# A change to a kernel

A Trainium2 kernel in Tile. Each change is traced through the code before it is run; then its result is given, and at the end why.

## The inputs

From the reference program:

~~~python
D_MODEL = 1024
BATCH = 1
SEQ = 1024
DEPTH = 1
DEC_BATCH = 8
DEC_SEQ = 16
PAST_LEN = 2048
CHUNK = 64
HEAD_DIM = 64
H_A = 8
H_B = 8
W_A = H_A * HEAD_DIM
W_B = H_B * HEAD_DIM
BAND_CHUNKS = 8
BAND_PAST = BAND_CHUNKS * CHUNK
BAND_LEN = BAND_PAST + CHUNK
MAX_REL = 128
Q_BLOCK = 128
PLE_DIM = 256
PEER_HEADS = 8
PEER_DK = 128
N_KEYS = 128
N_EXPERTS = N_KEYS * N_KEYS
PEER_TOPK = 16
PEER_TOKEN_BLOCK = 256
RMS_EPS = 1e-6
FORGET_BIAS_INIT = 3.0
IN_W = 3 * W_A + H_A + 3 * W_B + 2 * D_MODEL
IN_SPLITS = [int(s) for s in np.cumsum([W_A, W_A, W_A, H_A, W_B, W_B, W_B, D_MODEL])]
kernel_name = "fox_chunkband_peer_streaming_encoder"
~~~

The reference program's inputs, by name, type and shape:

~~~text
x_prompt: float32 [1, 1024, 1024]
x_sample: float32 [8, 16, 1024]
cache_a_k: float32 [1, 8, 2048, 8, 64]
cache_a_v: float32 [1, 8, 2048, 8, 64]
cache_a_logf: float32 [1, 8, 2048, 8]
cache_b_k: float32 [1, 8, 512, 8, 64]
cache_b_v: float32 [1, 8, 512, 8, 64]
p_prompt: float32 [1, 1, 1024, 256]
p_sample: float32 [1, 8, 16, 256]
g_mix: float32 [1, 1024]
w_in: float32 [1, 1024, 5128]
b_f: float32 [1, 8]
qn_a: float32 [1, 64]
kn_a: float32 [1, 64]
qn_b: float32 [1, 64]
kn_b: float32 [1, 64]
rel_bias_b: float32 [1, 8, 257]
w_up_a: float32 [1, 512, 1024]
w_up_b: float32 [1, 512, 1024]
w_out: float32 [1, 1024, 1024]
g_ffn: float32 [1, 1024]
peer_wq: float32 [1, 1024, 1024]
peer_subkeys: float32 [1, 8, 2, 128, 64]
peer_u: float32 [1, 16384, 1024]
peer_v: float32 [1, 16384, 1024]
g_ple: float32 [1, 1024]
w_ple_gate: float32 [1, 1024, 1024]
w_ple_proj: float32 [1, 256, 1024]
~~~

## The kernel

This version passes the check below. Parts that the changes do not touch are left out, as marked.

~~~python
# ... lines 1 to 5 stand in the diff
from concourse.masks import make_identity
F32 = mybir.dt.float32
F32R = mybir.dt.float32r
BF = mybir.dt.bfloat16
I32 = mybir.dt.int32
U32 = mybir.dt.uint32
AF = mybir.ActivationFunctionType
OP = mybir.AluOpType
AX = mybir.AxisListType
PSUM = bass.MemoryType.PSUM
P = 128
D = 1024
NT = 9
# ... lines 19 to 45 stand in the diff
        return stack.enter_context(tc.tile_pool(name=name, bufs=bufs, reuse_waits="tile", **kw))
    const = pool(top, "const")
    dram = pool(top, "dram", space=bass.MemoryType.DRAM)
    psb = psz = pss = None
    wide = [0]
    def psum(stack, nb, ns, w):
        nonlocal psb, psz, pss
        psb = pool(stack, f"psb{w}", nb, space=PSUM)
        psz = pool(stack, f"psz{w}", 2, space=PSUM)
        pss = pool(stack, f"pss{w}", ns, space=PSUM)
        wide[0] = w
    def sbank(name):
        return pss.tile([P, wide[0]], F32, tag="s2", name=name)
    small = pool(top, "small", SM)
    gat = steps = None
# ... lines 61 to 72 left out
    m_diag = const.tile([P, P], BF, name="m_diag")
    m_corner = const.tile([P, 64], BF, name="m_corner")
    nc.vector.memset(m_corner[0:64, :], 0.0)
    nc.vector.memset(m_corner[64:128, :], BIG)
    m_new = [const.tile([P, P], BF, name=f"m_new{s}") for s in range(2)]
    m_blk = [const.tile([P, P], BF, name=f"m_blk{s}") for s in range(2)]
    sel_p = const.tile([P, 8, P], F32R, name="sel_p")
# ... lines 80 to 83 left out
    def const_loads():
        nc.sync.dma_start(qn, I["qn"])
        nc.vector.tensor_scalar(qn, qn, -0.125, None, op0=OP.mult)
        nc.sync.dma_start(kn, I["kn"].rearrange("(o a) c -> o a c", o=1).broadcast_to([P, 2, P]))
        nc.sync.dma_start(bfv, I["b_f"].rearrange("(o a) -> o a", o=1).broadcast_to([P, 8]))
        nc.sync.dma_start(rb0, I["rb0"].rearrange("(o a) -> o a", o=1).broadcast_to([P, 8]))
# ... lines 90 to 92 left out
    fr = ExitStack()
    act = pool(fr, "act")
    wst = whl = lo_eng = None
    wmax = [512]
    def wpools(stack, name, w, ns, nh):
        nonlocal wst, whl
        wmax[0] = w
        wst = pool(stack, f"wst{name}", ns)
        whl = pool(stack, f"whl{name}", nh)
    carry = act.tile([40, 1], F32, name="carry")
# ... lines 103 to 123 stand in the diff
            a, b_, c, d_ = (mk[:, P * k:P * k + P] for k in range(4))
            a3, b3, c3, d3 = (x.rearrange("p (b j) -> p b j", j=16) for x in (a, b_, c, d_))
            keep(b3, z3, [[-32, 8], [0, 16]], BIG, 128 * s, 1)
            keep(b3, b3, [[32, 8], [0, 16]], BIG, 31 - 128 * s, -1)
            nc.vector.tensor_copy(m_blk[s], b_)
            keep(a3, b3, [[-32, 8], [-1, 16]], BIG, 128 * s, 1)
            keep(c3, z3, [[-32, 8], [-1, 16]], BIG, 128 * s - 16, 1)
            keep(d3, z3, [[32, 8], [0, 16]], BIG, 15 - 128 * s, -1)
# ... lines 132 to 145 stand in the diff
            for t, off in ((t1, 0), (t2, 64)):
                for u in range(2):
                    for s in range(2):
                        v = t[:, 2 * u + s, :].rearrange("p (b h i) -> p b h i", b=4, h=2)
                        o4 = one[:, 0:P].rearrange("p (b h i) -> p b h i", b=4, h=2)
                        base = off + 32 * s + 2 * (2 * q + u)
                        keep(v, o4, [[-8, 4], [-1, 2], [0, 16]], 0.0, -base, 1)
                        keep(v, v, [[8, 4], [1, 2], [0, 16]], 0.0, base, -1)
            nc.vector.tensor_tensor(sel_s[:, 4 * q:4 * q + 4, :], t1, t2, op=OP.add)
        return sel_s
    def wload(src, nk, w, name, extra=None, eng=None):
        out = []
        tot = w + (8 if extra is not None else 0)
        for k0 in range(0, nk, 2):
            n = min(2, nk - k0)
            st = wst.tile([P, 2, wmax[0]], F32, tag="st", name=f"{name}s{k0}")
            nc.sync.dma_start(st[:, 0:n, 0:w], src[:, k0:k0 + n, :])
            if extra is not None:
                nc.sync.dma_start(st[:, 0:n, w:tot], extra[:, k0:k0 + n, :])
            hi = whl.tile([P, 2, wmax[0]], F32R, tag="hi", name=f"{name}h{k0}")
            lo = whl.tile([P, 2, wmax[0]], F32R, tag="lo", name=f"{name}l{k0}")
            nc.scalar.copy(hi[:, 0:n, 0:tot], st[:, 0:n, 0:tot])
            (eng or lo_eng).tensor_tensor(lo[:, 0:n, 0:tot], st[:, 0:n, 0:tot], hi[:, 0:n, 0:tot].bitcast(F32), op=OP.subtract)
            for j in range(n):
                out.append((hi[:, j, 0:tot], lo[:, j, 0:tot]))
        return out
    def mm3(out, lh, ll, ws, a=0, b=None, first=True, last=True):
        nk = len(ws)
        for k, (wh, wl) in enumerate(ws):
            nc.tensor.matmul(out, lh[:, k, :], wh[:, a:b], start=first and k == 0, stop=False)
            nc.tensor.matmul(out, lh[:, k, :], wl[:, a:b], start=False, stop=False)
            nc.tensor.matmul(out, ll[:, k, :], wh[:, a:b], start=False, stop=last and k == nk - 1)
    def rstd_of(ss, n, w, name):
        r = small.tile([P, 8], F32, tag="rstd", name=f"{name}r")
        nc.vector.tensor_scalar(r[:, 0:w], ss, 1.0 / n, EPS, op0=OP.mult, op1=OP.add)
        nc.gpsimd.tensor_tensor(r[:, 0:w], r[:, 0:w], half[:, 0:w], op=OP.pow)
        return r[:, 0:w]
    def transposed(aT, row, s0, name, scale=None):
        aTh, aTl = aT
        for q in range(2):
# ... lines 186 to 189 left out
            oh = aTh[:, 4 * q:4 * q + 4, s0:s0 + P]
            ol = aTl[:, 4 * q:4 * q + 4, s0:s0 + P]
            if scale is None:
# ... lines 193 to 197 left out
    def norm_phase(g, tiles, aT):
        rs = ExitStack()
        row = pool(rs, f"row{g}", 2, **({"side": "right"} if g == 0 else {}))
        xs = []
        for t in tiles:
            xs.append(row.tile([P, D], F32, tag="x", name=f"x{t}", bufs=len(tiles) if g == 0 else 2))
            nc.sync.dma_start(xs[-1], I["x"][t * P:(t + 1) * P, :])
            if len(xs) == 1:
                gm = row.tile([P, D], F32, name=f"gm{g}", bufs=1)
                nc.sync.dma_start(gm, I["gv"][0:1, :].broadcast_to([P, D]))
        if g == 0:
            const_loads()
        for n, t in enumerate(tiles):
            x = xs[n]
            sq = row.tile([P, D], F32, tag="sq", name=f"sq{t}")
            ss = small.tile([P, 8], F32, tag="ss", name=f"ss{t}")
            nc.scalar.activation(sq, x, AF.Square, accum_out=ss[:, 0:1])
            r = rstd_of(ss[:, 0:1], D, 1, f"n1{t}")
            nc.vector.scalar_tensor_tensor(sq, x, r, gm, op0=OP.mult, op1=OP.mult)
            transposed(aT, sq, n * P, f"n1{t}")
        rs.close()
    def attention_phase(g, tiles, aT, yT):
        st = ExitStack()
        nts = len(tiles)
        aTh, aTl = aT
        npr = max([t + 1 for t in tiles if t != TS] + [0])
        slot = {t: t for t in range(npr)}
        slot[TS] = npr
        WK = npr * P
        pmax[0] = WK
        wpools(st, f"u{g}", 392, 2, NH[g])
        at = pool(st, f"at{g}", 2)
# ... lines 230 to 242 stand in the diff
            if hi > 0:
                lo = 0 if br == 0 else max(0, hi - 4)
                if lo < hi:
                    nc.sync.dma_start(kT[:, lo * P:hi * P], kT_d[u, :, lo * P:hi * P])
                    nc.sync.dma_start(vU[:, lo:hi, :], v_d[u, :, lo:hi, :])
            Dn = None
            if br == 1:
                Dn = at.tile([P, 2, 256], F32, tag="Dn", name=f"Dn{g}{u}")
                nc.sync.dma_start(Dn, I["biasP"][u - 4])
                for h in range(2):
# ... lines 253 to 255 left out
                    nc.vector.memset(Dn[0:64, h, 192:256], BIG)
            return ws, kT, vU, Dn
        def project(u, n, t, ws, kT, vU, Dn):
            br = u // 4
            nm = f"{g}{u}{t}"
            z = zbank(f"z{nm}")
            w = 392 if u == UNITS[0] else 384
# ... lines 263 to 269 stand in the diff
            r = rstd_of(ss[:, 0:4], 64, 4, f"kq{nm}")
            nc.vector.tensor_tensor(kq.rearrange("p (h c) -> p h c", h=4), z[:, 0:256].rearrange("p (h c) -> p h c", h=4),
                                    r.unsqueeze(2).broadcast_to([P, 4, 64]), op=OP.mult)
            nc.vector.tensor_tensor(kq[:, 0:P], kq[:, 0:P], kn[:, br, :], op=OP.mult)
            vt = vU[:, slot[t], :]
            nc.scalar.copy(vt, z[:, 256:384])
            if br == 0:
                rows = slice(t * P, (t + 1) * P)
                ko, vo, cu = O["kA"], O["vA"], u
            elif t >= 4:
                rows = slice((t - 4) * P, (t - 3) * P)
                ko, vo, cu = O["kB"], O["vB"], u - 4
            else:
                ko = None
            if ko is not None:
                nc.sync.dma_start(ko[rows, cu * P:(cu + 1) * P], kq[:, 0:P])
                nc.sync.dma_start(vo[rows, cu * P:(cu + 1) * P], vt)
# ... lines 287 to 293 stand in the diff
                nc.scalar.copy(kTs, tp[:, 0:P])
                q4 = qp.rearrange("p a c -> p (a c)").rearrange("p (b h i) -> p b h i", b=8, h=2)
                for h in range(2):
                    s = slice(64 * h, 64 * h + 64)
                    nc.scalar.activation(q4[s, :, h, :], tp[s, P:2 * P].rearrange("p (b i) -> p b i", i=16),
                                         AF.Copy, scale=qn[s, br:br + 1])
                pending.append(decode(u, br, qp, kTs, vU[:, slot[TS], :], n, at, dec, yT))
            else:
                nc.scalar.copy(kT[:, t * P:(t + 1) * P], tp[:, 0:P])
                for h in range(2):
                    s = slice(64 * h, 64 * h + 64)
                    nc.scalar.activation(qp[s, h, :], tp[s, P:2 * P], AF.Copy, scale=qn[s, br:br + 1])
                if g < len(GROUPS) - 1:
                    nc.sync.dma_start(kT_d[u, :, t * P:(t + 1) * P], kT[:, t * P:(t + 1) * P])
                    nc.sync.dma_start(v_d[u, :, t, :], vt)
                pending.append([lambda: prompt(g, u, br, t, n, qp, kT, vU, Dn, at, yT)])
        def order(p):
            if TS not in tiles:
# ... lines 312 to 319 stand in the diff
            pending.clear()
            for n, t in enumerate(tiles):
                project(u, n, t, *unit)
                if u != UNITS[0]:
                    for f in last[n]:
                        f()
            last = order(list(pending))
            if u == UNITS[0]:
                logf(g, tiles, fl, at, dec)
        for l in last:
            for f in l:
                f()
        return st
    def logf(g, tiles, fl, at, dec):
        n = len(tiles)
        a = fl.rearrange("p n h -> p (n h)")
        w = n * 8
        l = [at.tile([P, 40], F32, name=f"lg{g}{i}", bufs=1) for i in range(6)]
# ... lines 338 to 340 left out
        nc.vector.tensor_scalar(w_, u_, 1.0, None, op0=OP.add)
        nc.vector.tensor_scalar(d_, w_, -1.0, None, op0=OP.add)
        nc.scalar.activation(w_, w_, AF.Ln)
        nc.vector.tensor_scalar(e_, d_, 0.0, None, op0=OP.is_equal)
        nc.vector.tensor_tensor(d_, d_, e_, op=OP.add)
# ... lines 346 to 349 left out
        nc.vector.tensor_tensor(t_, t_, e_, op=OP.add)
        nc.vector.tensor_scalar(w_, a, 0.0, None, op0=OP.min)
        l40 = at.tile([P, n, 40], F32, name=f"l40{g}", bufs=1)
# ... lines 353 to 357 left out
        lT = at.tile([P, pmax[0] // P, P], F32, tag="pT", name=f"lT{g}", bufs=PB[pmax[0] > 512]) if pmax[0] // P >= n else None
        lT = at.tile([P, n, P], F32, name=f"lT{g}", bufs=1) if lT is None else lT
        lT = lT[0:40, 0:n, :]
        for i, t in enumerate(tiles):
# ... lines 362 to 364 left out
        for i, t in enumerate(tiles):
            nc.sync.dma_start(O["lf"][:, t * P:(t + 1) * P], lT[0:8, i, :])
        pt = [t for t in tiles if t != TS]
        if pt:
            i0 = tiles.index(pt[0])
            c0, c1 = pt[0] * P, (pt[-1] + 1) * P
            if c0 == 0:
                nc.vector.memset(cP.bitcast(F32), 0.0)
            c32 = at.tile([P, pmax[0]], F32, tag="p", name=f"c32{g}", bufs=PB[pmax[0] > 512])[0:40, 0:c1 - c0]
# ... lines 374 to 380 stand in the diff
        if TS in tiles:
            i = tiles.index(TS)
            nc.sync.dma_start(lf_d, lT[0:8, i, :])
            cs = dec.tile([P, 2176], F32, tag="N", name="cs")
            for q in range(2):
                nc.sync.dma_start(cs[64 * q:64 * q + 64, 0:2048], I["lfA"])
                nc.sync.dma_start(cs[64 * q:64 * q + 64, 2048:2064], lf_d.rearrange("h (b i) -> b h i", i=16))
            nc.vector.tensor_tensor_scan(cs[:, 0:2064], ones.broadcast_to([P, 2064]), cs[:, 0:2064], 0.0, op0=OP.mult, op1=OP.add)
            cS = dec.tile([P, 2064], F32R, name="cS", bufs=1)
# ... lines 390 to 393 left out
    def softmax_rows(N, n, nmin, at, name):
        p = at.tile([P, pmax[0]], F32, tag="p", name=f"p{name}", bufs=PB[pmax[0] > 512])
# ... lines 396 to 400 left out
    def prompt(g, u, br, t, n, qp, kT, vU, Dn, at, yT):
        nm = f"{g}{u}{t}"
        nk = t + 1 if br == 0 else min(t, 4) + 1
        k0 = t + 1 - nk
        W = nk * P
        po = bank(f"po{nm}")
        both = W <= 512 and wide[0] == 1024
        for h in range(2):
# ... lines 409 to 411 left out
            for c0 in range(0, W, 512):
                c1 = min(W, c0 + 512)
                last = c1 == W
                rhs = kT[:, k0 * P + c0:k0 * P + c1]
                if br == 0:
                    nc.tensor.matmul(N[:, c0:c1], qp[:, h, :], rhs, start=True, stop=False)
                    nc.tensor.matmul(N[:, c0:c1], sel_p[:, 2 * u + h, :], cP[:, c0:c1], start=False, stop=not last)
                    if last:
                        nc.tensor.matmul(N[:, W - P:W], ident_b, m_diag, start=False, stop=True)
                else:
                    corner = nk == 5 and c0 == 0
                    nc.tensor.matmul(N[:, c0:c1], qp[:, h, :], rhs, start=True, stop=not corner)
# ... lines 424 to 426 left out
            if br == 0:
                nc.vector.tensor_reduce(mn[:, 0:1], N[:, 0:W], axis=AX.X, op=OP.min)
                m = mn[:, 0:1]
            else:
# ... lines 431 to 433 left out
                nc.vector.tensor_tensor_reduce(N[:, W - v:W], N[:, W - v:W], Dn[:, h, 256 - v:256], 1.0,
                                               mn[:, 0:1] if W > v else 3.0e38, OP.add, OP.min, mn[:, 1:2])
                m = mn[:, 1:2]
            p = softmax_rows(N[:, 0:W], W, m, at, f"{nm}{h}")
            pT = at.tile([P, pmax[0] // P, P], F32, tag="pT", name=f"pT{nm}{h}", bufs=PB[pmax[0] > 512])
# ... lines 439 to 447 left out
        nc.scalar.copy(yT[:, u, n * P:(n + 1) * P], po[:, 0:P])
    def decode(u, br, qp, kTs, vU, n, at, dec, yT):
        uu = u % 4
        L = 2048 if br == 0 else 512
        nj = L // P
        nk = nj + 1
        W = L + P
        q3 = qp.rearrange("p a c -> p (a c)").rearrange("p (b q) -> p b q", b=8)
        state = {}
        def scores(s):
# ... lines 458 to 479 left out
            for q in range(nch + 1):
                w = 512 if q < nch else P
                ps = sbank(f"S{nm}{q}")[:, 0:w]
                if br == 0:
# ... lines 484 to 487 left out
                    nc.tensor.matmul(ps, decode.sel[:, 2 * uu + s, :], rc, start=True, stop=False)
                if q == nch:
                    nc.tensor.matmul(ps, ident_b, (m_new if br == 0 else m_blk)[s], start=br == 1, stop=False)
                for b4 in range(4):
                    rhs = kc[b4][q] if q < nch else kTs
                    nc.tensor.matmul(ps[32 * b4:32 * b4 + 32, :], q3[:, 4 * s + b4, :], rhs,
                                     start=br == 1 and q < nch, stop=True)
                if br == 0:
# ... lines 496 to 505 left out
            if br == 0:
                nc.vector.tensor_reduce(mn[:, 6:7], mn[:, 0:nch + 1], axis=AX.X, op=OP.min)
            sm = small.tile([P, 2], F32, tag="smd", name=f"sm{nm}", bufs=3)
            nc.scalar.activation(N[:, 0:W], N[:, 0:W], AF.Exp, bias=mn[:, 6:7] if br == 0 else mn[:, 0:1],
# ... lines 510 to 512 left out
        def outputs(s):
            nm = f"d{u}{s}"
            N, sm = state[s]
            pT = dec.tile([P, 17, P], F32, tag="pT", name=f"pT{nm}", bufs=1)
# ... lines 517 to 523 left out
            for j0 in range(0, nk, 4):
                vcs = []
                for b4 in range(4):
# ... lines 527 to 529 left out
                    vc = dec.tile([P, 4, P], F32, tag="kc", name=f"vc{nm}{b4}{j0}", bufs=KC)
                    nc.sync.dma_start(vc, I["vA" if br == 0 else "vB"][4 * s + b4, uu, :, j0:j0 + 4, :])
# ... lines 532 to 537 left out
            ob = dec.tile([P, P], F32, tag="ob", name=f"ob{nm}")
# ... lines 539 to 541 left out
            for h in range(2):
                src = yd[64 * h:64 * h + 64, 0:P].rearrange("p (b h i) -> p b h i", b=4, h=2)[:, :, h, :]
                dst = yT[64 * h:64 * h + 64, u, n * P + 64 * s:n * P + 64 * s + 64].rearrange("p (b i) -> p b i", i=16)
                nc.scalar.copy(dst, src)
        return [lambda: scores(0), lambda: scores(1), lambda: outputs(0), lambda: outputs(1)]
    h1_d = [dram.tile([P, D], F32, name=f"h1_d{t}") for t in range(NT)]
    n2_d = [dram.tile([P, D], F32, name=f"n2_d{t}") for t in range(NT)]
    rt_d = [dram.tile([3, P, P], F32, name=f"rt_d{t}") for t in range(NT)]
    DT = list(DENSE)
    TD = len(DT) * P
    NC = TD // 64
    G_d = dram.tile([NC, P, P, 64], F32, name="G_d")
    h2_d = [dram.tile([P, D], F32, name=f"h2_d{t}") for t in range(NT)]
    ge_d = dram.tile([len(PRE), P, TD], F32, name="ge_d")
    def merge_phase(g, tiles, ym, aT, yT):
        st = ExitStack()
# ... lines 558 to 564 stand in the diff
        for cg in range(2):
# ... lines 566 to 572 stand in the diff
                    zp = zbank(f"zg{g}{cg}{br}{t}")
                    mm3(zp, aTh[:, :, ns], aTl[:, :, ns], ws)
                    tg = mg.tile([P, 512], F32, tag="tg", name=f"tg{g}{cg}{br}{t}", bufs=3)
                    nc.scalar.activation(tg, zp, AF.Tanh, scale=0.5)
                    pu = bank(f"pu{g}{cg}{br}{t}")
                    for k in range(4):
                        nc.tensor.matmul(pu, yT[:, 4 * br + k, ns], up[:, k, :], start=k == 0, stop=k == 3)
                    if br == 0:
                        nc.vector.scalar_tensor_tensor(mrow[n][:, cs], tg, 1.0, pu, op0=OP.add, op1=OP.mult)
                    else:
                        nc.vector.scalar_tensor_tensor(tg, tg, 1.0, pu, op0=OP.add, op1=OP.mult)
                        nc.vector.tensor_tensor(mrow[n][:, cs], mrow[n][:, cs], tg, op=OP.add)
        for n, t in enumerate(tiles):
            transposed(aT, mrow[n], n * P, f"mt{g}{t}", scale=0.5)
        m1.close()
        ym.close()
        wpools(st, f"o{g}", 512, 2, 6)
        mg = pool(st, f"mh{g}", 2)
        gf = mg.tile([P, D], F32, name=f"gf{g}", bufs=1)
        nc.sync.dma_start(gf, I["gv"][1:2, :].broadcast_to([P, D]))
        for cg in range(2):
            cs = slice(cg * 512, cg * 512 + 512)
            ws = wload(I["wout"][cg], 8, 512, f"wo{g}{cg}")
            for n, t in enumerate(tiles):
                ns = slice(n * P, n * P + P)
                xr = mg.tile([P, 512], F32, tag="xr", name=f"xr{g}{cg}{t}", bufs=3)
                nc.sync.dma_start(xr, I["x"][t * P:(t + 1) * P, cs])
                zp = zbank(f"zo{g}{cg}{t}")
                mm3(zp, aTh[:, :, ns], aTl[:, :, ns], ws)
                nc.vector.tensor_tensor(mrow[n][:, cs], zp, xr, op=OP.add)
        for n, t in enumerate(tiles):
            nc.sync.dma_start(h1_d[t], mrow[n])
            n2 = mg.tile([P, D], F32, tag="n2", name=f"n2{g}{t}", bufs=4)
            ss = small.tile([P, 8], F32, tag="ss", name=f"ss2{t}")
            nc.scalar.activation(n2, mrow[n], AF.Square, accum_out=ss[:, 0:1])
            r = rstd_of(ss[:, 0:1], D, 1, f"n2{t}")
            nc.vector.scalar_tensor_tensor(n2, mrow[n], r, gf, op0=OP.mult, op1=OP.mult)
            nc.sync.dma_start(n2_d[t], n2)
            transposed(aT, n2, n * P, f"n2t{g}{t}")
        st.close()
    def route_phase(g, tiles, aT, first=None):
        r2s = ExitStack()
        aTh, aTl = aT
        r2 = pool(r2s, f"r2{g}", 1, side="right")
        st = ExitStack()
        wpools(st, f"q{g}", 512, 2, 3)
        rt = pool(st, f"rt{g}", 2)
        if first is not None:
            first()
        iota16 = r2.tile([P, 1, 16], BF, name=f"iota16{g}")
        nc.gpsimd.iota(iota16, pattern=[[0, 1], [1, 16]], base=0, channel_multiplier=0,
# ... lines 624 to 626 left out
        for p in range(2):
            nc.sync.dma_start(skbd[64 * p:64 * p + 64, :, P * p:P * p + P], I["sk"][p])
        nts = len(tiles)
        T = nts * P
        nsp = -(-T // 512)
        Nw = T // nsp
        tops = [r2.tile([P, 16, 16], F32, name=f"tops{g}{n}") for n in range(nts)]
        topi = [r2.tile([P, 16, 16], mybir.dt.uint16, name=f"topi{g}{n}") for n in range(nts)]
        for h in range(8):
            sg = wst.tile([P, 8, P], F32, tag="st", name=f"wq{g}{h}s")
            nc.sync.dma_start(sg, I["wq"][h])
            hi = whl.tile([P, 8, P], F32R, tag="hi", name=f"wq{g}{h}h")
            lo = whl.tile([P, 8, P], F32R, tag="lo", name=f"wq{g}{h}l")
            nc.scalar.copy(hi, sg)
            lo_eng.tensor_tensor(lo, sg, hi.bitcast(F32), op=OP.subtract)
            qT = rt.tile([P, T], F32, tag="qT", name=f"qT{g}{h}")
            for s in range(nsp):
                c = slice(s * Nw, (s + 1) * Nw)
                ps = zbank(f"qp{g}{h}{s}")
# ... lines 646 to 650 left out
            for n, t in enumerate(tiles):
# ... lines 652 to 655 left out
                with tc.high_priority(offset=MID[g]):
# ... lines 657 to 659 left out
        st.close()
        res = {}
        with tc.high_priority(offset=MID[g]):
            for n, t in enumerate(tiles):
                res[t] = route_tile(r2, iota16, tops[n], topi[n], f"{g}{t}", t)
        return r2s, res
# ... lines 666 to 671 left out
    def route_tile(rt, iota16, tops, topi, nm, t):
        s4 = tops.rearrange("p (h q) k -> p h q k", q=2)
        cs = rt.tile([P, 8, 80], F32, tag="cs", name=f"cs{nm}")
        s1, s2 = s4[:, :, 0, :], s4[:, :, 1, :]
        nc.vector.tensor_tensor(cs[:, :, 0:64].rearrange("p h (a b) -> p h a b", b=8),
                                s1[:, :, 0:8].unsqueeze(3).broadcast_to([P, 8, 8, 8]),
                                s2[:, :, 0:8].unsqueeze(2).broadcast_to([P, 8, 8, 8]), op=OP.add)
        nc.vector.tensor_tensor(cs[:, :, 64:72], s1[:, :, 0:1].broadcast_to([P, 8, 8]), s2[:, :, 8:16], op=OP.add)
        nc.vector.tensor_tensor(cs[:, :, 72:80], s1[:, :, 8:16], s2[:, :, 0:1].broadcast_to([P, 8, 8]), op=OP.add)
# ... lines 681 to 685 left out
        sm = small.tile([P, 8], F32, tag="gs", name=f"gs{nm}", bufs=2)
        nc.vector.tensor_tensor(gt, bv, bv[:, :, 0:1].broadcast_to([P, 8, 16]), op=OP.subtract)
        nc.scalar.activation(gt, gt, AF.Exp)
        nc.vector.tensor_reduce(sm, gt, axis=AX.X, op=OP.add)
# ... lines 690 to 703 left out
        nc.vector.scalar_tensor_tensor(tt, c, -1.0, e9, op0=OP.add, op1=OP.mult)
        nc.vector.tensor_tensor(r, r, tt, op=OP.add)
# ... lines 706 to 708 left out
        nc.vector.tensor_tensor(ab[:, 1, :], tt, e8, op=OP.add)
# ... lines 710 to 713 left out
        for q in range(2):
            for hf in range(2):
                hs = slice(64 * hf, 64 * hf + 64)
                oh = rt.tile([P, 64, 16], BF, tag="oh", name=f"oh{nm}{q}{hf}", bufs=2)
                nc.scalar.copy(oh, ab[:, q, hs].unsqueeze(2).broadcast_to([P, 64, 16]))
                nc.vector.tensor_tensor(oh, oh, iota16.broadcast_to([P, 64, 16]), op=OP.is_equal)
                o4 = oh.rearrange("p (h k) a -> p h k a", h=4)
                nc.vector.tensor_tensor(o4, o4, i4[:, 4 * hf:4 * hf + 4, q, :].unsqueeze(2).broadcast_to([P, 4, 16, 16]),
                                        op=OP.mult)
                for w in (8, 4, 2):
                    nc.vector.tensor_tensor(oh[:, :, 0:w], oh[:, :, 0:w], oh[:, :, w:2 * w], op=OP.add)
                nc.vector.tensor_tensor(ij[:, q, hs], oh[:, :, 0], oh[:, :, 1], op=OP.add)
        if t in DENSE:
# ... lines 727 to 734 stand in the diff
    def gather_steps(tiles, res):
        for t in tiles:
            gi, gg = res[t]
            n2 = gat.tile([P, D], F32, tag="gn2", name=f"gn2{t}", bufs=1)
            nc.sync.dma_start(n2, n2_d[t])
            ya = gat.tile([P, D], F32, tag="gya", name=f"gya{t}", bufs=1)
            nc.sync.dma_start(ya, h1_d[t])
            hid = gat.tile([P, P], F32, tag="hid", name=f"hid{t}", bufs=1)
            for k in range(2 * P):
                r = gat.tile([P, D], F32, tag="ring", name=f"{'uv'[k // P]}{t}_{k % P}", bufs=RING)
                kk = k % P
                nc.gpsimd.indirect_dma_start(out=r, out_offset=None, in_=I["pu" if k < P else "pv"],
                                             in_offset=bass.IndirectOffsetOnAxis(ap=gi[:, kk:kk + 1], axis=0))
                if k < P:
                    nc.vector.scalar_tensor_tensor(r, r, 1.0, n2, op0=OP.mult, op1=OP.mult, accum_out=hid[:, kk:kk + 1])
                else:
                    nc.vector.scalar_tensor_tensor(ya, r, hid[:, kk:kk + 1], ya, op0=OP.mult, op1=OP.add)
                if k == P - 1:
                    nc.scalar.activation(hid, hid, AF.Gelu_apprx_tanh)
                    nc.vector.tensor_tensor(hid, hid, gg, op=OP.mult)
                if k == 2 * P - 1:
                    nc.sync.dma_start(h2_d[t], ya)
                yield
    def gathers(n, after=None):
        with ExitStack() as e:
            e.enter_context(tc.high_priority(offset=LOW))
            if after is not None:
                e.enter_context(tc.issue_after(after.ins))
            for _ in range(n):
                next(steps, None)
    def ple_phase(hp, gtiles, dtiles, yacc, aTd):
        st = ExitStack()
        ga = pool(st, "pga", side="right")
        pl = pool(st, "pl", 2)
        wpools(st, "p", 512, 2, 5)
        TG = len(gtiles) * P
        aTg = (ga.tile([P, 8, TG], F32R, name="aTgh"), ga.tile([P, 8, TG], F32R, name="aTgl"))
        gp = pl.tile([P, D], F32, name="gp", bufs=1)
        nc.sync.dma_start(gp, I["gv"][2:3, :].broadcast_to([P, D]))
        wpp = pl.tile([P, 2, 2, 512], F32, name="wpp", bufs=1)
        nc.sync.dma_start(wpp, I["wpp"].rearrange("c p k n -> p c k n"))
        items = []
        for n, t in enumerate(gtiles):
            items.append((t, n, aTg, None))
        for n, t in enumerate(dtiles):
            items.append((t, n, aTd, yacc[n]))
        for t, n, aT, h2 in items:
            if h2 is None:
                h2 = hp.tile([P, D], F32, tag="s", name=f"h2{t}", bufs=3)
                nc.sync.dma_start(h2, h2_d[t])
            n3 = hp.tile([P, D], F32, tag="s", name=f"n3{t}", bufs=3)
            ss = small.tile([P, 8], F32, tag="ss", name=f"ss3{t}")
            nc.scalar.activation(n3, h2, AF.Square, accum_out=ss[:, 0:1])
            r = rstd_of(ss[:, 0:1], D, 1, f"n3{t}")
            nc.vector.scalar_tensor_tensor(n3, h2, r, gp, op0=OP.mult, op1=OP.mult)
            transposed(aT, n3, n * P, f"n3t{t}")
        for cg in range(2):
            cs = slice(cg * 512, cg * 512 + 512)
            ws = wload(I["wpg"][cg], 8, 512, f"wp{cg}")
            for t, n, aT, h2 in items:
                ns = slice(n * P, n * P + P)
                pT = pl.tile([P, 2, P], F32, tag="pT", name=f"ppT{cg}{t}")
                nc.sync.dma_start(pT, I["pT"][:, :, t * P:(t + 1) * P])
                if h2 is None:
                    hr = pl.tile([P, 512], F32, tag="hr", name=f"hr{cg}{t}")
# ... lines 800 to 802 left out
                zp = zbank(f"zp{cg}{t}")
                mm3(zp, aT[0][:, :, ns], aT[1][:, :, ns], ws)
                tg = pl.tile([P, 512], F32, tag="tg", name=f"tgp{cg}{t}")
                nc.scalar.activation(tg, zp, AF.Tanh, scale=0.5)
                pp = bank(f"pp{cg}{t}")
                for k in range(2):
                    nc.tensor.matmul(pp, pT[:, k, :], wpp[:, cg, k, :], start=k == 0, stop=k == 1)
# ... lines 810 to 813 left out
    def expand_phase():
        st = ExitStack()
        ex = pool(st, "ex", 2)
        W = 8
        iota = ex.tile([P, W, P], BF, name="iota", bufs=1)
        nc.gpsimd.iota(iota, pattern=[[0, W], [1, P]], base=0, channel_multiplier=0, allow_small_or_imprecise_dtypes=True)
        iota_i = ex.tile([P, P, W], BF, name="iota_i", bufs=1)
        nc.gpsimd.iota(iota_i, pattern=[[1, P], [0, W]], base=0, channel_multiplier=0, allow_small_or_imprecise_dtypes=True)
# ... lines 822 to 832 left out
        ready = prepare(DT[0])
        for n, t in enumerate(DT):
            rb, gT = ready
            for c0 in range(0, P, W):
# ... lines 837 to 856 left out
                if c0 == 64 and n + 1 < len(DT):
                    ready = prepare(DT[n + 1])
                if c0 % 64 == 64 - W:
                    nc.sync.dma_start(G_d[2 * n + c0 // 64], stage)
        st.close()
    nsp = -(-TD // 512)
    Nw = TD // nsp
    def split(out_h, out_l, src, eng):
        nc.scalar.copy(out_h, src)
        return eng.tensor_tensor(out_l, src, out_h.bitcast(F32), op=OP.subtract)
    def hidden(dn, ge, j, n2h, n2l, eng, pre=False):
        us = dn.tile([P, D], F32, tag="s", name=f"us{j}", bufs=3).rearrange("p (k i) -> p k i", k=8)
        nc.sync.dma_start(us, I["uT"][j])
        uh = dn.tile([P, 8, P], F32R, tag="uh", name=f"uh{j}")
        ul = dn.tile([P, 8, P], F32R, tag="ul", name=f"ul{j}")
        split(uh, ul, us, eng)
# ... lines 873 to 877 left out
        for k in range(8):
            for q, (a, b) in enumerate(((uh, n2h), (uh, n2l), (ul, n2h))):
# ... lines 880 to 882 left out
        for sp in range(nsp):
            nc.scalar.activation(ge[:, sp * Nw:(sp + 1) * Nw], ps[sp][:, 0:Nw], AF.Gelu_apprx_tanh)
    def hidden_phase(dn, n2h, n2l):
        with tc.high_priority(offset=FILL):
            for q, j in enumerate(PRE):
                ge = dn.tile([P, TD], F32, tag="ge", name=f"gp{j}")
                hidden(dn, ge, j, n2h, n2l, nc.gpsimd, True)
                nc.sync.dma_start(ge_d[q], ge)
    def dense_phase(hp, yacc, n2h, n2l):
        st = ExitStack()
        dn = pool(st, "dn", 2)
        GR = 4
        def weights(j):
# ... lines 896 to 899 left out
            ge = hp.tile([P, TD], F32, tag="ge", name=f"ge{j}")
            if j in PRE:
                nc.sync.dma_start(ge, ge_d[PRE.index(j)])
            else:
                hidden(hp, ge, j, n2h, n2l, nc.vector)
            ge3 = ge.rearrange("p (c t) -> p c t", t=64)
# ... lines 906 to 912 stand in the diff
            nc.sync.dma_start(vs, I["pv"][j * P:(j + 1) * P, :])
            vh = dn.tile([P, D], F32R, tag="vh", name=f"vh{j}", bufs=4)
            vl = dn.tile([P, D], F32R, tag="vl", name=f"vl{j}", bufs=4)
            split(vh, vl, vs, nc.vector)
            return vh, vl
        def down(grp, jn):
            for n in range(len(DT)):
                ns = slice(n * P, n * P + P)
                py = sbank(f"py{jn}{n}")
                for q, (vh, vl, wh, wl) in enumerate(grp):
                    a, z = q == 0, q == len(grp) - 1
                    for hf in range(2):
                        c = slice(512 * hf, 512 * hf + 512)
                        nc.tensor.matmul(py[:, c], wh[:, ns], vh[:, c], start=a, stop=False)
                        nc.tensor.matmul(py[:, c], wh[:, ns], vl[:, c], start=False, stop=False)
                        nc.tensor.matmul(py[:, c], wl[:, ns], vh[:, c], start=False, stop=z)
                nc.vector.tensor_tensor(yacc[n], yacc[n], py, op=OP.add)
        ws = [weights(0)]
        for j in range(0, P, GR):
# ... lines 932 to 936 left out
            if j == 0:
                for n, t in enumerate(DT):
                    nc.sync.dma_start(yacc[n], h1_d[t])
            down([v + w for v, w in zip(vs, ws)], j)
            ws = ws[GR:]
        st.close()
    def drain(g, tiles, aT):
        ym = ExitStack()
# ... lines 945 to 1002 stand in the diff
    "b_f": (8,), "rb0": (8,), "biasP": (4, 128, 2, 256), "biasS": (8, 16, 528), "lfA": (64, 2048),
    "kA": (8, 4, 128, 2048), "vA": (8, 4, 128, 16, 128), "kB": (8, 4, 128, 512), "vB": (8, 4, 128, 4, 128),
    "wg": (2, 128, 8, 1024), "wup": (2, 128, 8, 512), "wout": (2, 128, 8, 512), "wq": (8, 128, 8, 128),
    "sk": (2, 64, 8, 128), "wpg": (2, 128, 8, 512), "wpp": (2, 128, 2, 512), "pT": (128, 2, 1152),
    "pu": (16384, 1024), "pv": (16384, 1024), "uT": (128, 128, 8, 128),
}
OUTS = {"y": (1152, 1024), "kA": (1152, 512), "vA": (1152, 512), "lf": (8, 1152), "kB": (640, 512), "vB": (640, 512)}
def layout(i):
    import numpy as np
# ... lines 1012 to 1015 left out
    for br in range(2):
        o = 0 if br == 0 else 1544
# ... lines 1018 to 1038 left out
    out = {
        "x": x, "gv": np.stack([a["g_mix"][0], a["g_ffn"][0], a["g_ple"][0]]),
        "wu": np.stack(units), "wfl": w[:, 1536:1544].reshape(8, 128, 8).transpose(1, 0, 2),
# ... lines 1042 to 1059 left out
def kernel(**inputs):
    import numpy as np
    import concourse.bacc as bacc
    from concourse.bass_utils import run_bass_kernel_spmd
# ... lines 1064 to 1071 left out
    with tile.TileContext(nc, schedule_with_timeline_sim=True) as tc:
        build(tc, ins, outs)
# ... lines 1074 to 1085 left out
~~~

## The check

Each version is built for the chip and then run in the instruction-level simulator with its race detector on. The run must end, and the outputs must be finite and agree with the reference within bounds. A version can fail by a data race, a semaphore race, a deadlock, NaN or inf, wrong values, a read of memory that it has not written, or a refusal by the build. The simulator fills memory that was never written with NaN and refuses most reads of bytes that still belong to an earlier tile. Tile gives a tile its slot at its first write; tiles of one tag take their slots in the order in which the code first writes them, while other ready work may be reordered; a deadlock over slots is found when the kernel is built.

## Change 1, to the kernel above

~~~diff
--- before.py
+++ after.py
@@ -1,5 +1,5 @@
-import math
 from contextlib import ExitStack
+from itertools import chain
 import concourse.bass as bass
 import concourse.tile as tile
 from concourse import mybir
@@ -19,27 +19,26 @@
 TS = 8
 BIG = 1.0e30
 EPS = 1e-6
-GROUPS = ([8, 0, 1, 2], [3, 4, 5, 6, 7])
-DENSE = (3, 4, 5, 6, 7)
+GROUPS = ([0, 1], [8, 2, 3], [4, 5, 6, 7])
+DENSE = (4, 5, 6, 7)
 PRE = tuple(range(3, 128, 4)) + tuple(range(1, 128, 32))
-KC = 15
+KC = 10
 NP = 4
 SM = 6
 PB = (2, 2)
 SETUP = -1500
 SC = 3
-NH = (6, 5)
+NH = (6, 5, 5)
 RING = 4
 GD = 2
 SR = 2
 UNITS = (4, 0, 1, 5, 2, 6, 3, 7)
 LOW = -1000000
-G0 = 400
-G1 = 5
-G2 = 5
+GA = 512
+GB = 300
 FILL = -300000
-MID = (-500000, 0)
-def build(tc, I, O, dbg=None, stop=None):
+MID = (-500000, -500000, 0)
+def build(tc, I, O):
     nc = tc.nc
     top = ExitStack()
     def pool(stack, name, bufs=1, **kw):
@@ -103,21 +102,35 @@
     cP = act.tile([P, 1024], F32R, name="cP")
     ones = act.tile([P, 1], F32, name="ones")
     nc.vector.memset(ones, 1.0)
-    def setup_masks(dec):
+    def keep(out, in_, pattern, fill, base, cm):
+        nc.gpsimd.affine_select(out, in_, pattern=pattern, compare_op=OP.is_ge, fill=fill,
+                                base=base, channel_multiplier=cm)
+    def prompt_masks(pl):
+        def tmp(name):
+            return pl.tile([P, 512], F32, name=f"pm_{name}", bufs=1)
+        f = tmp("f")[:, 0:P]
+        z = tmp("zero")[:, 0:P]
+        one = tmp("one")
+        nc.vector.memset(z, 0.0)
+        nc.vector.memset(one, 1.0)
+        keep(f, z, [[-1, P]], BIG, 0, 1)
+        nc.vector.tensor_copy(m_diag, f)
+        for q in range(2):
+            t1 = tmp(f"t1{q}").rearrange("p (h c) -> p h c", h=4)
+            t2 = tmp(f"t2{q}").rearrange("p (h c) -> p h c", h=4)
+            o3 = one.rearrange("p (h c) -> p h c", h=4)
+            for t, off in ((t1, 4 * q), (t2, 32 + 4 * q)):
+                keep(t, o3, [[-1, 4], [0, P]], 0.0, -off, 1)
+                keep(t, t, [[1, 4], [0, P]], 0.0, off, -1)
+            nc.vector.tensor_tensor(sel_p[:, 4 * q:4 * q + 4, :], t1, t2, op=OP.add)
+    def decode_masks(dec):
         sel_s = dec.tile([P, 8, P], F32R, name="sel_s", bufs=1)
         def tmp(name):
             return dec.tile([P, 512], F32, tag="kc", name=name, bufs=KC)
-        zero = tmp("zero")[:, 0:P]
-        nc.vector.memset(zero, 0.0)
+        z = tmp("zero")[:, 0:P]
+        nc.vector.memset(z, 0.0)
         one = tmp("one")
         nc.vector.memset(one, 1.0)
-        def keep(out, in_, pattern, fill, base, cm):
-            nc.gpsimd.affine_select(out, in_, pattern=pattern, compare_op=OP.is_ge, fill=fill,
-                                    base=base, channel_multiplier=cm)
-        z = zero
-        f = tmp("f")[:, 0:P]
-        keep(f, z, [[-1, P]], BIG, 0, 1)
-        nc.vector.tensor_copy(m_diag, f)
         z3 = z.rearrange("p (b j) -> p b j", j=16)
         for s in range(2):
             mk = tmp(f"mk{s}")
@@ -132,14 +145,6 @@
             nc.vector.tensor_tensor(c, c, d_, op=OP.min)
             nc.vector.tensor_tensor(a, a, c, op=OP.max)
             nc.vector.tensor_copy(m_new[s], a)
-        for q in range(2):
-            t1 = tmp(f"t1{q}").rearrange("p (h c) -> p h c", h=4)
-            t2 = tmp(f"t2{q}").rearrange("p (h c) -> p h c", h=4)
-            o3 = one.rearrange("p (h c) -> p h c", h=4)
-            for t, off in ((t1, 4 * q), (t2, 32 + 4 * q)):
-                keep(t, o3, [[-1, 4], [0, P]], 0.0, -off, 1)
-                keep(t, t, [[1, 4], [0, P]], 0.0, off, -1)
-            nc.vector.tensor_tensor(sel_p[:, 4 * q:4 * q + 4, :], t1, t2, op=OP.add)
         for q in range(2):
             t1 = tmp(f"t1{q}s").rearrange("p (h c) -> p h c", h=4)
             t2 = tmp(f"t2{q}s").rearrange("p (h c) -> p h c", h=4)
@@ -230,13 +235,16 @@
         dec = pool(st, f"dec{g}", 2) if TS in tiles else None
         if dec is not None:
             with tc.high_priority(offset=SETUP):
-                decode.sel = setup_masks(dec)
+                decode.sel = decode_masks(dec)
+        if g == 0:
+            with tc.high_priority(offset=SETUP):
+                prompt_masks(pool(st, "pm"))
         fl = at.tile([P, nts, 8], F32, name=f"fl{g}", bufs=1)
         pending = []
         def load_unit(u):
             br = u // 4
             ws = wload(I["wu"][u], 8, 384, f"wu{g}{u}", extra=I["wfl"] if u == UNITS[0] else None,
-                       eng=nc.vector if (u == UNITS[0]) == (g == 0) else None) if g == 0 else wload(I["wu"][u], 8, 384, f"wu{g}{u}", extra=I["wfl"] if u == UNITS[0] else None, eng=nc.gpsimd if u in UNITS[0:NP] else None)
+                       eng=(nc.vector if u == UNITS[0] else nc.gpsimd) if g == 0 else nc.gpsimd if u in UNITS[0:NP] else nc.vector)
             kT = at.tile([P, WK], F32, tag="kT", name=f"kT{g}{u}")
             vU = at.tile([P, npr + (TS in tiles), P], F32, tag="vU", name=f"vU{g}{u}")
             hi = min(x for x in tiles if x != TS)
@@ -263,7 +271,7 @@
             mm3(z[:, 0:w], aTh[:, :, n * P:(n + 1) * P], aTl[:, :, n * P:(n + 1) * P], ws)
             if u == UNITS[0]:
                 nc.vector.tensor_tensor(fl[:, n, :], z[:, 384:392], bfv, op=OP.add)
-            kq = at.tile([P, 256], F32, tag="kq", name=f"kq{nm}", bufs=3 if g == 0 else 2)
+            kq = at.tile([P, 256], F32, tag="kq", name=f"kq{nm}", bufs=3 if TS in tiles else 2)
             ss = small.tile([P, 8], F32, tag="ss", name=f"ssz{nm}")
             for h in range(4):
                 nc.scalar.activation(kq[:, 64 * h:64 * h + 64], z[:, 64 * h:64 * h + 64], AF.Square, accum_out=ss[:, h:h + 1])
@@ -287,7 +295,7 @@
             tp = bank(f"tp{nm}")
             nc.tensor.transpose(tp[:, 0:P], kq[:, 0:P], ident)
             nc.tensor.transpose(tp[:, P:2 * P], kq[:, P:2 * P], ident)
-            qp = at.tile([P, 2, P], F32, tag="qp", name=f"qp{nm}", bufs=2 * nts if g == 0 else nts + 1)
+            qp = at.tile([P, 2, P], F32, tag="qp", name=f"qp{nm}", bufs=2 * nts if TS in tiles else nts + 1)
             nc.gpsimd.memset(qp, 0.0)
             if t == TS:
                 kTs = at.tile([P, P], F32, tag="kTs", name=f"kTs{nm}")
@@ -312,8 +320,7 @@
                 return p
             d = p[tiles.index(TS)]
             r = [x for i, x in enumerate(p) if i != tiles.index(TS)]
-            out = [[d[0]], [r[0][0], d[1]], [r[1][0], d[2]], [r[2][0], d[3]]]
-            return out
+            return [[d[0]], [r[0][0], d[1]], [r[1][0], d[2], d[3]]]
         last = []
         for u in UNITS:
             unit = load_unit(u)
@@ -374,7 +381,7 @@
             nc.vector.tensor_tensor_scan(c32, ones[0:40, :].broadcast_to([40, c1 - c0]),
                                          lT[:, i0:i0 + len(pt), :].rearrange("p n c -> p (n c)"),
                                          0.0 if c0 == 0 else carry, op0=OP.mult, op1=OP.add)
-            if g == 0:
+            if g < len(GROUPS) - 1:
                 nc.vector.tensor_copy(carry, c32[:, c1 - c0 - 1:c1 - c0])
             nc.scalar.copy(cP[0:40, c0:c1], c32)
             nc.vector.tensor_tensor(cP[32:40, c0:c1], c32[32:40, :], cP[32:40, c0:c1].bitcast(F32), op=OP.subtract)
@@ -558,7 +565,7 @@
         aTh, aTl = aT
         mr = pool(st, f"mr{g}", 1, side="right")
         m1 = ExitStack()
-        wpools(m1, f"m{g}", 512, 2, 6 if g == 0 else 5)
+        wpools(m1, f"m{g}", 512, 2, 6 if g < 2 else 5)
         mg = pool(m1, f"mg{g}", 2)
         nts = len(tiles)
         mrow = [mr.tile([P, D], F32, name=f"mr{g}{n}", bufs=1) for n in range(nts)]
@@ -566,7 +573,7 @@
             cs = slice(cg * 512, cg * 512 + 512)
             for br in range(2):
                 ws = wload(I["wg"][cg, :, :, br * 512:br * 512 + 512], 8, 512, f"wg{g}{cg}{br}")
-                up = mg.tile([P, 4, 512], F32, tag="up", name=f"up{g}{cg}{br}", bufs=2 if g == 0 else 1)
+                up = mg.tile([P, 4, 512], F32, tag="up", name=f"up{g}{cg}{br}", bufs=2 if g < 2 else 1)
                 nc.sync.dma_start(up, I["wup"][cg, :, 4 * br:4 * br + 4, :])
                 for n, t in enumerate(tiles):
                     ns = slice(n * P, n * P + P)
@@ -727,8 +734,8 @@
             for k, src in enumerate((ij[:, 0, :], ij[:, 1, :], gt.rearrange("p h k -> p (h k)"))):
                 nc.sync.dma_start(rt_d[t][k], src)
             return None
-        gi = gat.tile([P, P], I32, tag="gi", name=f"gi{t}", bufs=4)
-        gg = gat.tile([P, P], F32, tag="gg", name=f"gg{t}", bufs=4)
+        gi = gat.tile([P, P], I32, tag="gi", name=f"gi{t}", bufs=5)
+        gg = gat.tile([P, P], F32, tag="gg", name=f"gg{t}", bufs=5)
         nc.vector.scalar_tensor_tensor(gi, ij[:, 1, :], 128.0, ij[:, 0, :], op0=OP.mult, op1=OP.add)
         nc.vector.tensor_copy(gg, gt.rearrange("p h k -> p (h k)"))
         return gi, gg
@@ -906,7 +913,7 @@
             nc.vector.tensor_tensor(ge3, ge3, gj, op=OP.mult)
             wh = dn.tile([P, TD], F32R, tag="wh", name=f"wh{j}", bufs=5)
             wl = dn.tile([P, TD], F32R, tag="wl", name=f"wl{j}", bufs=5)
-            gathers(G1 if j in PRE else G2, split(wh, wl, ge, nc.vector))
+            gathers((j + 1) * left[0] // P - j * left[0] // P, split(wh, wl, ge, nc.vector))
             return wh, wl
         def values(j):
             vs = dn.tile([P, D], F32, tag="s", name=f"vs{j}", bufs=SR)
@@ -945,58 +952,54 @@
         ypp = pool(ym, f"yt{g}")
         yT = ypp.tile([P, 8, len(tiles) * P], F32, name=f"yT{g}")
         attention_phase(g, tiles, aT, yT).close()
-        if stop == "att":
-            for n, t in enumerate(tiles):
-                nc.sync.dma_start(dbg["yT"][:, :, t * P:(t + 1) * P], yT[:, :, n * P:(n + 1) * P])
-            ym.close()
-            return
         merge_phase(g, tiles, ym, aT, yT)
     def pair(stack, g, n, **kw):
         p = pool(stack, f"aT{g}", **kw)
         return tuple(p.tile([P, 8, n * P], F32R, name=f"aT{q}{g}") for q in "hl")
-    A, B = GROUPS
-    lo_eng = nc.gpsimd
+    GT = [t for g in GROUPS for t in g if t not in DENSE]
+    gs = ExitStack()
+    gat = pool(gs, "gat", side="right")
+    steps = iter(())
+    left = [2 * P * len(GT) - GA - GB]
+    held = ExitStack()
+    aT = None
     p0 = ExitStack()
     psum(p0, 3, 3, 512)
-    s0 = ExitStack()
-    aT0 = pair(s0, 0, len(A))
-    norm_phase(0, A, aT0)
-    drain(0, A, aT0)
-    p0.close()
-    psum(top, 2, 2, 1024)
-    lo_eng = nc.vector
-    s1 = ExitStack()
-    aT1 = pair(s1, 1, len(B), side="right")
-    if stop is None or stop == "full":
-        sg = ExitStack()
-        gat = pool(sg, "gat", side="right")
-        r2s, res = route_phase(0, A, aT0, lambda: norm_phase(1, B, aT1))
-        r2s.close()
-        s0.close()
-        steps = gather_steps(A, res)
-        gathers(G0)
-    else:
-        s0.close()
-        norm_phase(1, B, aT1)
-    drain(1, B, aT1)
+    for g, tiles in enumerate(GROUPS):
+        last = g == len(GROUPS) - 1
+        if last:
+            p0.close()
+            psum(top, 2, 2, 1024)
+        lo_eng = nc.gpsimd if g < 2 else nc.vector
+        mine = ExitStack()
+        new = pair(mine, g, len(tiles), side="right" if g % 2 else "left")
+        if g == 0:
+            norm_phase(g, tiles, new)
+        else:
+            r2s, res = route_phase(g - 1, GROUPS[g - 1], aT, lambda: norm_phase(g, tiles, new))
+            r2s.close()
+            held.close()
+            steps = chain(steps, gather_steps(GROUPS[g - 1], res))
+            gathers(GA if g == 1 else GB)
+        held, aT = mine, new
+        drain(g, tiles, aT)
+    de = ExitStack()
+    hs = ExitStack()
+    hp = pool(hs, "hp", 2)
+    r2s, res = route_phase(2, GROUPS[2], aT)
+    hidden_phase(hp, *aT)
+    r2s.close()
+    expand_phase()
+    dp = pool(de, "dp")
+    yacc = [dp.tile([P, D], F32, name=f"yacc{t}") for t in DT]
+    dense_phase(hp, yacc, *aT)
+    gathers(9999)
+    gs.close()
+    ple_phase(hp, GT, DT, yacc, aT)
+    de.close()
+    hs.close()
+    held.close()
     fr.close()
-    if stop is None or stop == "full":
-        de = ExitStack()
-        hs = ExitStack()
-        hp = pool(hs, "hp", 2)
-        r2s, res = route_phase(1, B, aT1)
-        hidden_phase(hp, *aT1)
-        r2s.close()
-        expand_phase()
-        dp = pool(de, "dp")
-        yacc = [dp.tile([P, D], F32, name=f"yacc{t}") for t in DT]
-        dense_phase(hp, yacc, *aT1)
-        gathers(9999)
-        sg.close()
-        ple_phase(hp, A, DT, yacc, aT1)
-        de.close()
-        hs.close()
-    s1.close()
     top.close()
 INS = {
     "x": (1152, 1024), "gv": (3, 1024), "wu": (8, 128, 8, 384), "wfl": (128, 8, 8), "qn": (128, 2), "kn": (2, 128),
~~~

### Trace

1. The hunks in order.
- Imports: `math` out, `chain` in. Constants: three groups, `DENSE` of four tiles, `KC` 15 to 10, `NH` and `MID` of three entries, `GA`, `GB`.
- Masks: `setup_masks` is split into `prompt_masks` (own pool "pm") and `decode_masks` (tag "kc").
- Attention: mask calls, engine of the low-part subtract, `bufs` of `kq` and `qp`, `order`, the `carry` condition.
- Merge: pool depths by `g < 2`.
- Routing: `gi`, `gg` at 5 slots.
- Dense: gather count per `j`.
- Driver: a loop over groups, pools on alternating sides, `gat` opened first, PSUM pools swapped before the last group.

2. Masks. In `prompt_masks` each temporary has its own name and no tag, as the `m_new` and `yacc` lists have in pools of one buffer: f, zero, one and four t tiles, seven of 2 KiB. `z` and `one` are memset before `keep` reads them, and each `t` is filled by the first `keep` before the second reads it. `m_diag` and all eight rows of `sel_p` are written in group 0 before any prompt unit is traced. In `decode_masks` the tag "kc" gets zero, one, mk0, mk1 and four t tiles: eight against 10 slots, so no slot wait arises. `z` and `one` stay live to their last reads. `m_new`, `m_blk` and `sel` are read only by `decode`, which runs only in group 1, after this call.

3. Does `KC = 10` starve `scores`? For `br == 0`, `kc[b4][q]` covers 4 x 4 tiles of 512 columns. The old 15 was also below 16, so slots already had to be recycled inside one call. The load order lies in left-out lines. With q-major loads, 10 slots hold two full q steps. With b4-major loads, ten hold (0,0..3), (1,0..3), (2,0..1). Matmuls (0,0), (1,0), (2,0) free three slots, loads (2,2), (2,3), (3,0) take them, and q = 0 finishes if slots come from a free pool. With the matmuls kept in traced order, a strict rotation would block. The printed lines do not show which holds, so some risk remains. The `vc` tiles come four per `j0`, below 10.

4. `order`. Group 1 is [8,2,3]: d is entry 0, r has two entries, and the result has three lists for n = 0, 1, 2: d0; r0,d1; r1,d2,d3. Both `scores` precede both `outputs`, so `state[s]` is filled. Groups 0 and 2 have no TS and take the early return, one list per tile. `last[n]` is in range throughout.

5. `qp` slots. Group 0: three slots, two alive from unit u, the third goes to unit u+1 at n = 0; the prompt at n = 0 is traced before the fourth allocation. Group 1: six slots for 3 + 3. Group 2: five for four tiles, same pattern. `kq` dies inside `project`. `kT` and `vU` of unit u+2 follow the last reader of unit u.

6. Prompt history. Group 1: `npr` = 4, `slot[TS]` = 4, `vU` has 5 entries, hi = 2, tiles 0 and 1 are loaded from `kT_d` and `v_d`, which group 0 wrote since g < 2. Group 2: hi = 4; tiles 0..3 were all written, and for `br == 1` lo = 0. The declared size of `kT_d` is left out; tile 3 is now written to it.

7. PSUM. Groups 0 and 1: 3 + 2 + 3 = 8 banks. The widest prompt in group 1 is t = 3, W = 512, exactly one 2 KiB bank, the limit the Trainium skill's PSUM page gives for one matmul output. Group 2: 2 + 2 + 2 x 2 = 8 banks; t = 7 has W = 1024, two matmuls of 512. `both` is now never true, since t = 4 has W = 640.

8. Forget gate. Group 0: c0 = 0, `cP` zeroed, `carry` written. Group 1: pt = [2,3], i0 = 1, c0..c1 = 256..512, the scan reads `carry`, then it is rewritten. Group 2: 512..1024 reads it. Were `carry` written only at g == 0, group 2 would be wrong; `if g < len(GROUPS) - 1:` closes that. `lT` needs 2, 3 and 4 rows against 2, 4 and 8 available.

9. Pool order. Right side: gat; aT1 above it; r2 and mr above that, each closed before aT1. Left side: act, aT0, freed by `held.close()` once the route pools are closed. Group 2: aT2 goes left over act, aT1 is freed from the right after r2. At the end dp, hp, aT2, act close in LIFO order. aT0 is read by `route_phase(0)` before `held.close()`.

10. Space, decode attention (bytes per partition). Before: aT 32768, yT 16384, wst 6272, whl 37632, at 33472, kc 30720 = 157248. After: aT 24576, yT 12288, wst 6272, whl 31360, at 33280, kc 20480, gat 30208 (4096 + 4096 + 512 + 16384 + 2560 + 2560) = 158464. That is 1216 more. Common visible parts: dec 39488 (4096 + 17408 + 8256 + 8704 + 1024), act 4160, const about 7424, small about 1000, giving about 210536 against about 208 KiB usable per the Trainium skill's SBUF page. About 2.4 KB is left before unseen tiles. It fits on the printed lines, but tightly.

11. Space elsewhere. Group 2 attention: aT 32768, gat 30208, yT 16384, weights 37632, at about 46 KB, fixed about 13 KB: near 175 KB. In `ple_phase`, `aTg` grows 8192 and act stays at 4160, against 8192 less for aT and 4096 less for `yacc`. No new peak.

12. Gathers. GT = [0,1,8,2,3], 1280 steps. GA = 512 ends exactly at the last yield of group 0's generator; the next call passes through `chain` to group 1's. GB = 300, left = 468. The sum over j of (j+1)*468//128 - j*468//128 is 468: j = 0 gives 3, j = 127 gives 4. 512 + 300 + 468 = 1280, and `gathers(9999)` only resumes exhausted iterators. `gi`/`gg` need 2 + 3 = 5 slots and have 5. `n2_d` and `h1_d` of a group are written in `drain` before its steps are traced; `h2_d` is complete before `ple_phase`.

13. Dense. TD = 512, nsp = 1, Nw = 512, one PSUM bank; NC = 8, and `G_d[2 * n + c0 // 64]` reaches index 7. `yacc` has four tiles, matching aT2. `MID[g]` and `NH[g]` have three entries each. `lo_eng` is set before each use. The visible callers of `build` pass three arguments, matching the new signature.

14. Weighing. No printed line breaks order, slots, shapes or indices. The riskiest new access is the group 1 and 2 read of `kT_d` and `carry`, closed by the `g < len(GROUPS) - 1` tests. What remains is SBUF room in decode attention (H) and slot recycling at `KC = 10` (D), both resting on unseen lines. The forecast is a pass.

Verdict before the run: it passes the check (chance of passing: 76 in 100).

### Result

The version passed the check. It also gave the right result on a Trainium2 chip.

## Why change 1 passed

A near version read memory that it had not written, or went out of bounds:

~~~text
RuntimeError: Attempt to read data for sbuf tensor sel_p_80 (id: 15) accessed memory that's uninitialized
~~~

From that version to this one:

~~~diff
--- before.py
+++ after.py
@@ -103,19 +103,33 @@
     ones = act.tile([P, 1], F32, name="ones")
     nc.vector.memset(ones, 1.0)
-    def setup_masks(dec):
+    def keep(out, in_, pattern, fill, base, cm):
+        nc.gpsimd.affine_select(out, in_, pattern=pattern, compare_op=OP.is_ge, fill=fill,
+                                base=base, channel_multiplier=cm)
+    def prompt_masks(pl):
+        def tmp(name):
+            return pl.tile([P, 512], F32, name=f"pm_{name}", bufs=1)
+        f = tmp("f")[:, 0:P]
+        z = tmp("zero")[:, 0:P]
+        one = tmp("one")
+        nc.vector.memset(z, 0.0)
+        nc.vector.memset(one, 1.0)
+        keep(f, z, [[-1, P]], BIG, 0, 1)
+        nc.vector.tensor_copy(m_diag, f)
+        for q in range(2):
+            t1 = tmp(f"t1{q}").rearrange("p (h c) -> p h c", h=4)
+            t2 = tmp(f"t2{q}").rearrange("p (h c) -> p h c", h=4)
+            o3 = one.rearrange("p (h c) -> p h c", h=4)
+            for t, off in ((t1, 4 * q), (t2, 32 + 4 * q)):
+                keep(t, o3, [[-1, 4], [0, P]], 0.0, -off, 1)
+                keep(t, t, [[1, 4], [0, P]], 0.0, off, -1)
+            nc.vector.tensor_tensor(sel_p[:, 4 * q:4 * q + 4, :], t1, t2, op=OP.add)
+    def decode_masks(dec):
         sel_s = dec.tile([P, 8, P], F32R, name="sel_s", bufs=1)
         def tmp(name):
             return dec.tile([P, 512], F32, tag="kc", name=name, bufs=KC)
-        zero = tmp("zero")[:, 0:P]
-        nc.vector.memset(zero, 0.0)
+        z = tmp("zero")[:, 0:P]
+        nc.vector.memset(z, 0.0)
         one = tmp("one")
         nc.vector.memset(one, 1.0)
-        def keep(out, in_, pattern, fill, base, cm):
-            nc.gpsimd.affine_select(out, in_, pattern=pattern, compare_op=OP.is_ge, fill=fill,
-                                    base=base, channel_multiplier=cm)
-        z = zero
-        f = tmp("f")[:, 0:P]
-        keep(f, z, [[-1, P]], BIG, 0, 1)
-        nc.vector.tensor_copy(m_diag, f)
         z3 = z.rearrange("p (b j) -> p b j", j=16)
         for s in range(2):
@@ -132,12 +146,4 @@
             nc.vector.tensor_tensor(a, a, c, op=OP.max)
             nc.vector.tensor_copy(m_new[s], a)
-        for q in range(2):
-            t1 = tmp(f"t1{q}").rearrange("p (h c) -> p h c", h=4)
-            t2 = tmp(f"t2{q}").rearrange("p (h c) -> p h c", h=4)
-            o3 = one.rearrange("p (h c) -> p h c", h=4)
-            for t, off in ((t1, 4 * q), (t2, 32 + 4 * q)):
-                keep(t, o3, [[-1, 4], [0, P]], 0.0, -off, 1)
-                keep(t, t, [[1, 4], [0, P]], 0.0, off, -1)
-            nc.vector.tensor_tensor(sel_p[:, 4 * q:4 * q + 4, :], t1, t2, op=OP.add)
         for q in range(2):
             t1 = tmp(f"t1{q}s").rearrange("p (h c) -> p h c", h=4)
@@ -230,5 +236,8 @@
         if dec is not None:
             with tc.high_priority(offset=SETUP):
-                decode.sel = setup_masks(dec)
+                decode.sel = decode_masks(dec)
+        if g == 0:
+            with tc.high_priority(offset=SETUP):
+                prompt_masks(pool(st, "pm"))
         fl = at.tile([P, nts, 8], F32, name=f"fl{g}", bufs=1)
         pending = []
~~~

The change puts `[0, 1]` first in `GROUPS` and moves `TS` to group 1. The weak place is the masks. `prompt` reads `sel_p` and, on the last chunk, `m_diag` whenever `br == 0`, and group 0 traces such prompts already.

In the near version both constants were still written inside `setup_masks`, called only under `if dec is not None:`, and `dec` exists only where `TS in tiles`. Group 0 therefore multiplied by `sel_p[:, 2 * u + h, :]` before any write was traced. The message names `sel_p_80` as uninitialized, which fits. Tile orders only the accesses it has traced, and `high_priority` cannot move a write from group 1 ahead of a read already traced in group 0.

The passing version writes both in `prompt_masks(pool(st, "pm"))` under `if g == 0:`, before any `load_unit` or `project`. What remains in `decode_masks` (`m_new`, `m_blk`, `sel_s`) is read only by `decode`, in group 1. In the kernel before the change, group 0 held tile 8, so `setup_masks` ran first and protected the same reads.

The deciding rule comes from the stated check and the message: unwritten memory may as a rule not be read as an operand of a plain matmul. How the near version would behave on a chip: not run.

The trace in hindsight. The forecast was right. Step 2 decided it: `m_diag` and `sel_p` are written in group 0 before any prompt unit. Step 14 then names `kT_d` and `carry` as riskiest, though the near version failed on `sel_p`; the closing line was already in step 2.

The recount gives 158464 bytes against 157248 (1216 more), 210536 in the decode sum, and 512 + 300 + 468 = 1280 gathers.

The pass settles the doubts about `KC = 10` against 16 tiles (step 3), SBUF room (step 10) and the `kT_d` extent (step 6). Steps 3, 6 and 10 rested partly on left-out lines. Step 2 assumed that distinct names give the `pm_` tiles separate slots.

To carry over. When work is regrouped so that a different group runs first, check every constant whose setup hangs on a condition such as `TS in tiles`: its writer must be traced before the first read in the first group that reads it.
